# A change to a kernel

A Trainium2 kernel in raw Bass. Each change is traced through the code before it is run; then its result is given, and at the end why.

## The inputs

From the reference program:

~~~python
D_MODEL = 1024
BATCH = 1
SEQ = 256
DEPTH = 2
CHUNK = 64
N_A_LAYERS = max(1, DEPTH // 2)
N_B_LAYERS = DEPTH - N_A_LAYERS
N_HEADS = 16
HEAD_DIM = D_MODEL // N_HEADS
Q_BLOCK = 128
CONV_K = 31
N_EXPERTS = 16
N_GROUPS = 4
EXPERTS_PER_GROUP = N_EXPERTS // N_GROUPS
TOP_K = 2
D_EXPERT = D_MODEL
MOE_BLOCK = 256
ALPHA = (2.0 * DEPTH) ** 0.25
BETA = (8.0 * DEPTH) ** -0.25
LN_EPS = 1e-5
kernel_name = "yoco_conformer_fox_grouped_moe_deepnorm"
_drawn_inputs = setup_inputs
def setup_inputs(seed: int = 0) -> dict:
    key = jax.random.key(seed)
    ks = jax.random.split(key, 32)
    D, H, F, E = D_MODEL, N_HEADS, D_EXPERT, N_EXPERTS
    f32 = jnp.float32
    def nrm(i, shape, scale):
        return jax.random.normal(ks[i], shape, f32) * scale
    w_kvf = jnp.concatenate([
        nrm(20, (D, D), D ** -0.5),
        nrm(21, (D, D), BETA * D ** -0.5),
        nrm(22, (D, H), 0.1 * D ** -0.5)], axis=1)
    return {
        "x": nrm(0, (BATCH, SEQ, D), 1.0),
        "c": nrm(1, (BATCH, D), 1.0),
        "w_ada": nrm(2, (DEPTH, D, 6 * D), 0.1 * D ** -0.5),
        "b_ada": nrm(3, (DEPTH, 6 * D), 0.01),
        "ln_mix_g": 1.0 + nrm(4, (DEPTH, D), 0.02),
        "ln_mix_b": nrm(5, (DEPTH, D), 0.02),
        "ln_ffn_g": 1.0 + nrm(6, (DEPTH, D), 0.02),
        "ln_ffn_b": nrm(7, (DEPTH, D), 0.02),
        "w_pw1": nrm(8, (N_A_LAYERS, D, 2 * D), D ** -0.5),
        "b_pw1": nrm(9, (N_A_LAYERS, 2 * D), 0.01),
        "w_dw": nrm(10, (N_A_LAYERS, CONV_K, 1, D), CONV_K ** -0.5),
        "b_dw": nrm(11, (N_A_LAYERS, D), 0.01),
        "conv_ln_g": 1.0 + nrm(12, (N_A_LAYERS, D), 0.02),
        "conv_ln_b": nrm(13, (N_A_LAYERS, D), 0.02),
        "w_pw2": nrm(14, (N_A_LAYERS, D, D), BETA * D ** -0.5),
        "b_pw2": nrm(15, (N_A_LAYERS, D), 0.01),
        "w_ada_kv": nrm(16, (D, 2 * D), 0.1 * D ** -0.5),
        "b_ada_kv": nrm(17, (2 * D,), 0.01),
        "w_kvf": w_kvf,
        "b_f": 1.0 + 4.0 * jax.random.uniform(ks[23], (H,), f32),
        "w_q": nrm(24, (N_B_LAYERS, D, D), D ** -0.5),
        "w_o": nrm(25, (N_B_LAYERS, D, D), BETA * D ** -0.5),
        "router_w": nrm(26, (D, E), D ** -0.5),
        "router_b": nrm(27, (E,), 0.01),
        "w_gate": nrm(28, (DEPTH, E, D, F), D ** -0.5),
        "w_up": nrm(29, (DEPTH, E, D, F), D ** -0.5),
        "w_down": nrm(30, (DEPTH, E, F, D), BETA * F ** -0.5),
    }
def setup_inputs(seed=0):
    import zlib
    import numpy as np
    out = dict(_drawn_inputs(seed))
    spreads = {}
    factors = {'b_pw1': 3.617, 'conv_ln_g': 3.615, 'b_ada_kv': 4.046}
    for name, (base, spread) in spreads.items():
        noise = np.random.default_rng([zlib.crc32(name.encode()), seed]).standard_normal(out[name].shape)
        drawn = base * np.exp(spread * noise) if base else spread * noise
        out[name] = __import__('jax').numpy.asarray(drawn.astype(out[name].dtype))
    for name, factor in factors.items():
        out[name] = (out[name] * factor).astype(out[name].dtype)
    return out
~~~

## The kernel

This version passes the check below. Parts that the changes do not touch are left out, as marked.

~~~python
import collections
import math
from contextlib import ExitStack
import concourse.bass as bass
from concourse import mybir
F32 = mybir.dt.float32
I32 = mybir.dt.int32
ALU = mybir.AluOpType
ACT = mybir.ActivationFunctionType
AX = mybir.AxisListType
P = 128
BANK = 512
# ... lines 13 to 17 left out
def trunk_kernel(nc, x, c, w_ada, b_ada, ln_mix_g, ln_mix_b, ln_ffn_g, ln_ffn_b,
# ... lines 19 to 21 left out
    DEPTH, E, D, F = w_gate.shape
    SEQ = x.shape[1]
    TAPS = w_dw.shape[1]
    HEADS = b_f.shape[0]
    HD = D // HEADS
    GROUPS, PER = 4, 4
    TT = SEQ // P
    KD = D // P
    KH = KD // 2
# ... lines 31 to 33 left out
    assert (D, F, TT, HD, E, DEPTH) == (1024, 1024, 2, 64, GROUPS * PER, 2)
    QUART = D // STRIPS
    NC = QUART // P
# ... lines 37 to 42 stand in the diff
    SHIFTED = SEQ + 4 * (FOURS - 1)
    ADA_G = 4
    L_ADA0_G0 = 0
    L_PW1 = L_ADA0_G0 + ADA_G
    L_ADA0_G1 = L_PW1 + 4
    L_PW2 = L_ADA0_G1 + ADA_G
    L_ADA0_G2 = L_PW2 + 2
    L_ADAKV = L_ADA0_G2 + ADA_G
    L_MOE0 = L_ADAKV + ADA_G
    L_ADA1_G1 = L_MOE0 + 6 * E
    L_WK = L_ADA1_G1 + ADA_G
    L_WV = L_WK + 2
    L_ADA1_G0 = L_WV + 2
    L_WQ = L_ADA1_G0 + ADA_G
    L_WO = L_WQ + 2
    L_ADA1_G2 = L_WO + 2
    L_MOE1 = L_ADA1_G2 + ADA_G
# ... lines 60 to 62 left out
    BY_VECTOR = range(L_ADA1_G0, L_ADA1_G0 + ADA_G)
    home, earlier, due, opens = [], [], [], {}
# ... lines 65 to 76 left out
        earlier.append(None if i in opens else last_in.get(s))
# ... lines 78 to 104 left out
    with ctx:
        def sb(name, shape, dt=F32):
            return ctx.enter_context(nc.sbuf_tensor(name, shape, dt))
        def sem(name):
            return ctx.enter_context(nc.semaphore(name))
# ... lines 110 to 112 left out
        xs = sb("xs", [P, TT, D])
        hs = sb("hs", [P, TT, D])
        work = sb("work", [P, 7168 + KD * SEQ])
        hT = work[:, 7168:7168 + KD * SEQ].rearrange("p (k t) -> p k t", k=KD)
        rows = sb("rows", [P, BANK])
        colv = sb("colv", [P, KD, NROWS])
        cact = sb("cact", [P, KD])
# ... lines 120 to 123 left out
        ident = sb("ident", [P, P])
        before = sb("before", [P, P])
# ... lines 126 to 128 left out
        lncol = sb("lncol", [P, 8, KD])
        rescol = sb("rescol", [P, 4, KD])
        row_or_one = sb("row_or_one", [P, P])
        warm = sb("warm", [P, 1])
# ... lines 133 to 140 left out
        negm = sb("negm", [P, TT])
        stats = sb("stats", [P, TT, STRIPS, 6])
        mv = sb("mv", [P, TT, 2])
        rstd = sb("rstd", [P, TT])
# ... lines 145 to 206 left out
        rT = xs[:, :, :].rearrange("p t d -> p (t d)").rearrange("p (k t) -> p k t", k=KD)
# ... lines 208 to 214 left out
        PS = ctx.enter_context(nc.psum_tensor("PS", [P, 8, BANK], F32))
        B_GATE, B_UP, B_Y, B_M = 4, 5, 6, 7
# ... lines 217 to 234 left out
        rT_ready = sem("rT_ready")
# ... lines 236 to 255 left out
        n_half = sem("n_half")
        XT_begun = sem("XT_begun")
        x_kept = sem("x_kept")
        ada_done = sem("ada_done")
        ada_added = sem("ada_added")
        spread = sem("spread")
# ... lines 262 to 268 stand in the diff
        conv_summed = sem("conv_summed")
        conv_stacked = sem("conv_stacked")
        mean_done = sem("mean_done")
# ... lines 272 to 356 left out
        def by_chunk(a):
            return a.rearrange("s (h p k) -> s h k p", h=2, k=KH)
        def sums_chunks(t, h):
            tile = PS[:, 2 * h:2 * h + 2, QUART * t:QUART * (t + 1)]
            return tile.rearrange("s b (p k) -> s b p k", k=KH)
        def hs_chunks(t, h):
            tile = hs[:, t, h * HALF:(h + 1) * HALF]
            return tile.rearrange("s (k b p) -> s b p k", b=2, k=KH)
        def chunks(tile, t):
            return tile[:, t, :].rearrange("s (h k p) -> s h k p", h=2, k=KH)
        def stacks(i):
            tile = hflat[:, i * D:(i + 1) * D] if i < 2 else colrows
            return tile.rearrange("p (g m c) -> p g m c", g=4, c=32)
# ... lines 370 to 376 stand in the diff
        block = ctx.enter_context(nc.Block())
        @block.sync
        def _(sp):
            def load(index, source):
                if index in opens:
                    sp.wait_ge(logits_parted, 2 * opens[index] + 2)
                elif earlier[index] is not None:
# ... lines 384 to 407 left out
            sp.dma_start(cact[:, :], c.rearrange("o (p k) -> (o p) k", p=P)).then_inc(c_in, 16)
# ... lines 409 to 424 left out
        def _(pool):
            pool.memset(rows[:, :], 0.0).then_inc(rows_zeroed, 1)
            pool.wait_ge(rows_zeroed, 1)
            pool.memset(rows[ONE_ROW:ONE_ROW + 1, :], 1.0).then_inc(rows_zeroed, 1)
            pool.wait_ge(rows_zeroed, 2)
            pool.memset(ident[:, :], 0.0).then_inc(consts, 1)
# ... lines 431 to 458 left out
            pool.tensor_copy(row_or_one[:, :], ident[:, :]).then_inc(consts, 1)
# ... lines 460 to 462 left out
            for s in range(4):
                pool.tensor_copy(lane[32 * s:32 * s + 32, :], ident[32 * s:32 * s + 32, 32 * s:32 * s + 32]).then_inc(consts, 1)
# ... lines 465 to 467 left out
            pool.wait_ge(h_turned, 4)
# ... lines 469 to 483 left out
            def affine(to, gain, offset, scale, shift):
                pool.tensor_tensor(acol[:, to, 0, :], lncol[:, gain, :], mcol[:, scale[0], scale[1], :], ALU.mult).then_inc(acol_part, 1)
                pool.tensor_tensor(acol[:, to, 1, :], lncol[:, offset, :], mcol[:, scale[0], scale[1], :], ALU.mult).then_inc(acol_part, 1)
# ... lines 487 to 506 left out
            affine(OF_KV, FFN_G, FFN_B, (ROW_KV, 1), (ROW_KV, 0))
# ... lines 508 to 513 left out
        def _(act):
            def load_rows(row, src):
                act.dma_start(rows[row:row + src.shape[0], :], src).then_inc(rows_in, 16)
            for t in range(TT):
                act.dma_start(xs[:, t, :], x[0, t * P:(t + 1) * P, :]).then_inc(x_in, 16)
            act.wait_ge(c_in, 16)
            act.activation(cact[:, :], cact[:, :], ACT.Silu).then_inc(c_acted, 1)
            act.wait_ge(rows_zeroed, 2)
            for l in range(DEPTH):
# ... lines 523 to 529 stand in the diff
            for r in range(4):
                act.dma_start(brow[32 * r:32 * r + 1, :], b_pw2).then_inc(brow_in, 16)
            act.wait_ge(c_acted, 1)
            act.activation(warm[:, :], cact[:, 0:1], ACT.Sigmoid)
            turned = [0]
            def copy_hT(scale, shift, ready=None):
                if ready is not None:
                    act.wait_ge(acol_ready, ready)
                for b in (0, 2):
                    act.wait_ge(h_turned, 4 * turned[0] + b + 1)
# ... lines 540 to 546 stand in the diff
                cols[0] += 1
                act.wait_ge(col_done, cols[0])
                n = end - first
                act.activation(mcol[:, first:end, :, :].rearrange("p r v k -> p (r v k)").rearrange("p (r q j) -> p j q r", q=4, j=4),
                               PS[:, bank, 0:16 * n].rearrange("p (j q r) -> p j q r", j=4, q=4), ACT.Copy).then_inc(col_copied, 1)
            def keep_g2(l):
                act.wait_ge(g2_spread, l + 1)
                act.activation(g2b, PS[:, (7, 6)[l], BANK - QUART:BANK], ACT.Copy).then_inc(g2_kept, 1)
            norms = [0]
            def layer_norm_root(*columns_of):
                l, of_moe = divmod(norms[0] // TT, 2)
                if not of_moe:
                    act.wait_ge(y_ready, l + 1)
                    for t in range(TT):
                        act.activation(hs[:, t, :], PS[:, 2 * t:2 * t + 2, :].rearrange("p b n -> p (b n)"),
                                       ACT.Copy).then_inc(y_read, 1)
                for t in range(TT):
                    act.wait_ge(ln_var, norms[0] + 1)
                    act.activation(rstd[:, t:t + 1], mv[:, t, 1:2], ACT.Sqrt, bias=eps[:, 0:1]).then_inc(ln_sd, 1)
                    norms[0] += 1
                if norms[0] < 2 * TT * DEPTH:
# ... lines 568 to 591 stand in the diff
                def hidden_of(n, j):
                    act.wait_ge(gate_done, n)
                    act.activation(hh, gate_ps, ACT.Silu).then_inc(sil_ready, 1)
                    take_x(n + 1)
                    act.wait_ge(hh_turned, n)
                    act.activation(hhT_all[:, bass.ds(j * QUART, QUART)], hhT_ps, ACT.Copy).then_inc(hhT_kept, 1)
                def result_of(n, j):
                    act.wait_ge(hhT_kept, n + 1)
                    act.wait_ge(yb_copied, n)
                    act.activation(hhT.rearrange("p c s -> p (c s)"), hhT_all[:, bass.ds(j * QUART, QUART)],
                                   ACT.Copy).then_inc(hhT_copied, 1)
                act.wait_ge(routed, l + 1)
                take_x(act.snap(n_act) + 1)
                for e in range(E):
                    blocks = act.value_load(blocks_i[0:1, e:e + 1], min_val=1, max_val=MOST)
                    if e == 1 and l == 0:
                        copy_cols(B_UP, ROW_KV, ROW_KV + 1)
# ... lines 609 to 619 left out
            act.activation(colv[:, :, :], PS[:, 6, 0:KD * 40].rearrange("p (k r) -> p k r", r=40)[:, :, 0:NROWS],
                           ACT.Copy).then_inc(cols_copied, 1)
# ... lines 622 to 624 left out
            def copy_taps():
                act.wait_ge(taps_spread, 1)
                spread4 = PS[:, 7, 0:4 * 64].rearrange("p (g k m) -> p g k m", g=4, k=KD)
                act.activation(taps4[:, :, :, 0:FOURS - 1], spread4[:, :, :, 0:FOURS - 1], ACT.Copy).then_inc(taps_copied, 1)
                act.activation(taps4[0:96, :, :, FOURS - 1:FOURS], spread4[0:96, :, :, FOURS - 1:FOURS],
                               ACT.Copy).then_inc(taps_copied, 1)
            act.wait_ge(cols_copied, 1)
            for f in range(KD):
# ... lines 633 to 635 left out
                act.activation(SG[:, f % 2, :], PS[:, f % 4, SEQ:2 * SEQ], ACT.Sigmoid,
                               bias=colv[:, f, ROW_BB:ROW_BB + 1]).then_inc(sig_ready, 1)
                if f == 1:
# ... lines 639 to 647 stand in the diff
                if n >= SHIFTS:
                    act.wait_ge(shift_used, n - SHIFTS + 1)
                act.activation(shifted(n), PS[:, 5 + n % 3, 0:SHIFTED], ACT.Copy).then_inc(shift_copied, 1)
            def take_conv(i):
                f = CONV_PE[i]
                act.wait_ge(shift_used, 4 * (i + 1))
                act.activation(CV[:, f, :], PS[:, f % 4, 0:SEQ], ACT.Identity,
                               bias=colv[:, f, ROW_BDW:ROW_BDW + 1]).then_inc(conv_stacked, 1)
# ... lines 656 to 665 left out
            act.activation(crstd, PS[:, 6, 0:SEQ], ACT.Sqrt, scale=1.0 / D, bias=eps[:, 0:1]).then_inc(csd_ready, 1)
            for k in range(KD):
                act.wait_ge(cnorm_ready, k + 1)
                act.activation(hT[:, k, :], CV[:, k, :], ACT.Silu, bias=colv[:, k, ROW_LNB:ROW_LNB + 1],
                               scale=colv[:, k, ROW_LNG:ROW_LNG + 1]).then_inc(z_ready, 1)
# ... lines 671 to 675 left out
            for b in range(4):
                act.wait_ge(k_done, 1)
                act.activation(KT[:, 2 * b:2 * b + 2, :], PS[:, b, :].rearrange("p (k t) -> p k t", k=2),
                               ACT.Copy).then_inc(k_copied, 1)
            copy_cols(1, 4, 5)
            for kk in range(2):
                act.wait_ge(f_parted, kk + 1)
                act.activation(fparts[:, kk, :], PS[:, 2 + kk, 0:SEQ], ACT.Copy).then_inc(f_kept, 1)
            copy_hT(acol[:, OF_Q, 0, :], acol[:, OF_Q, 1, :], 3)
            act.wait_ge(fz_ready, 1)
            act.activation(fe, fe, ACT.Exp, scale=-1.0).then_inc(fe_ready, 1)
            act.wait_ge(fe_ready, 1)
            act.activation(fe, fe, ACT.Ln, bias=ones[:, 0:1]).then_inc(fln_ready, 1)
            def take_q(i):
                act.wait_ge(q_done, i + 1)
                act.activation(QT[:, i, :], PS[:, (i + 1) % 2, SEQ:2 * SEQ], ACT.Copy,
                               scale=float(HD) ** -0.5).then_inc(q_copied, 1)
            def probs(i):
# ... lines 694 to 696 left out
                for r in range(2):
                    for t in range(TT):
                        bank = 4 + 2 * (i % 2) + r
# ... lines 700 to 703 left out
            def take_pT(i):
# ... lines 705 to 707 left out
                act.activation(PRT[1], PS[:, 3, 0:3 * P], ACT.Copy).then_inc(pT_copied, 1)
            def take_o(i):
                act.wait_ge(o_done, i + 1)
                act.activation(QT[:, i, :], PS[:, i % 2, 0:SEQ], ACT.Copy).then_inc(o_copied, 1)
# ... lines 712 to 727 left out
            for t in range(TT):
                act.wait_ge(x_done, t + 1)
                act.dma_start(out[0, t * P:(t + 1) * P, :], xs[:, t, :]).then_inc(out_done, 16)
            act.wait_ge(out_done, 16 * TT)
        @block.tensor
        def _(pe):
# ... lines 734 to 743 left out
            def bias_rows(index, bank):
                pe.wait_ge(rows_in, ROWS)
                pe.wait_ge(ada_added, adas[0])
# ... lines 747 to 755 left out
            def ada_load(index, j, bank):
                if j == 2:
                    bias_rows(index, bank)
                arrived(index + j)
                for kk in range(2):
                    k = 2 * j + kk
                    for q in range(4):
                        last = pe.matmul(PS[32 * q:32 * q + 32, bank, :], cact[:, k:k + 1].to_broadcast([P, 32]),
                                         quarter(index + j, kk, 2)[:, q * BANK:(q + 1) * BANK],
                                         start=(k == 0), stop=(k == KD - 1), tile_position=(0, 32 * q),
                                         skip_group_check=True)
                        if kk == q == 0:
                            behind(last)
                if j < ADA_G - 1:
                    last.then_inc(half_free, 1)
                else:
                    last.then_inc(ada_done, 1)
                    owed[0] = 1
# ... lines 774 to 777 left out
            def spread_row(row, bank):
                n = spreads[0]
                if n >= 2:
                    pe.wait_ge(spread_used, n - 1)
                for i in range(2):
                    strip = slice(row(i) // 32 * 32, row(i) // 32 * 32 + 32)
                    last = pe.matmul(PS[:, bank + i, :], ident[strip, row(i):row(i) + 1].to_broadcast([32, P]), rows[strip, :],
                                     start=True, stop=True, tile_position=(strip.start, 0), skip_group_check=True)
                    if i == 0:
                        behind(last)
                last.then_inc(spread, 1)
                spreads[0] += 1
            def spread_g2(l):
                for q in range(STRIPS):
                    s, first, row = 2 + q // 2, QUART * (q % 2), 32 * (2 + q // 2) + 3 * l + 3
                    last = pe.matmul(PS[32 * q:32 * q + 32, (7, 6)[l], BANK - QUART:BANK],
                                     ident[32 * s:32 * s + 32, row:row + 1].to_broadcast([32, 32]),
                                     rows[32 * s:32 * s + 32, first:first + QUART], start=True, stop=True,
                                     tile_position=(32 * s, 32 * q), skip_group_check=True)
                last.then_inc(g2_spread, 1)
            def columns(bank, first, end):
                n = end - first
                for j in range(4):
                    last = pe.matmul(PS[:, bank, 4 * n * j:4 * n * (j + 1)].rearrange("p (q r) -> p q r", q=4), rows[:, j:BANK:4],
                                     ident[:, :].rearrange("p (q r) -> p q r", q=4)[:, :, first:end],
                                     start=True, stop=True, skip_group_check=True)
                    if j == 0:
                        behind(last)
                last.then_inc(col_done, 1)
# ... lines 807 to 829 stand in the diff
                        between()
                    arrived(index + h)
                    for kk in range(KH):
                        k = KH * h + kk
                        if chunk_ready is not None:
                            pe.wait_ge(chunk_ready, k + 1)
                        for t in range(TT):
                            for q in range(2):
                                last = pe.matmul(PS[:, banks + 2 * t + q, :], moving[:, k, t * P:(t + 1) * P],
                                                 quarter(index + h, kk, KH)[:, q * BANK:(q + 1) * BANK],
                                                 start=(k == 0 and not begun), stop=(k == KD - 1), skip_group_check=True)
# ... lines 841 to 844 left out
                last.then_inc(done, 1)
                owed[0] = 1
            def project_T(index, banks, done, between=()):
                for h in range(2):
                    arrived(index + h)
                    for kk in range(KH):
                        k = KH * h + kk
                        for f in range(KD):
                            last = pe.matmul(PS[:, banks + f // 2, (f % 2) * SEQ:(f % 2 + 1) * SEQ],
                                             quarter(index + h, kk, KH)[:, f * P:(f + 1) * P], hT[:, k, :],
                                             start=(k == 0 and f % 2 == 0), stop=(k == KD - 1),
                                             skip_group_check=True)
                            if k == f == 0:
                                behind(last)
                    if h == 0:
                        last.then_inc(half_free, 1)
                        for rows in between:
                            rows()
                last.then_inc(done, 1)
# ... lines 864 to 870 stand in the diff
                                         rw[:, 2 * q:2 * q + 2, :].rearrange("p k e -> p (k e)"), hT[:, 2 * q + kk, :],
                                         start=True, stop=True, tile_position=(0, 32 * q), skip_group_check=True)
# ... lines 873 to 881 left out
                def residual():
                    pe.wait_ge(rT_ready, l + 1)
                    for t in range(TT):
                        for k in range(KD):
                            for half in range(2):
                                of = slice(64 * half, 64 * half + 64)
                                bank, at = 2 * (k // KH) + half, QUART * t + k % KH
                                pe.matmul(PS[:, bank, at:at + QUART - 3:KH], rT[of, k, t * P:(t + 1) * P], ident[of, of],
# ... lines 890 to 899 stand in the diff
                pe.matmul(PS[:, B_UP, E:2 * E], before[:, :], r_sel[:, 1, :], start=False, stop=True)
# ... lines 901 to 908 stand in the diff
                        for q in range(STRIPS):
                            last = pe.matmul(X_ps[SLOTS * q:SLOTS * (q + 1), :], G[:, t, :],
                                             hs[:, t, q * QUART:(q + 1) * QUART], start=(t == 0),
                                             stop=(t == TT - 1), tile_position=(0, SLOTS * q),
                                             skip_group_check=True)
# ... lines 914 to 916 left out
                def turn_x(n):
                    pe.wait_ge(X_copied, n + l)
                    for cc in range(NC):
                        last = pe.transpose(XT_ps[:, cc * P:(cc + 1) * P], Xg[:, cc * P:(cc + 1) * P], ident[:, :])
                    last.then_inc(X_turned, 1)
                def strips(load, h, rows, dst, signal):
                    arrived(load + h)
                    for kk in range(KH):
                        q, cc = divmod(KH * h + kk, NC)
                        for s in range(STRIPS):
                            last = pe.matmul(dst[SLOTS * s:SLOTS * (s + 1), :], rows[:, cc, SLOTS * q:SLOTS * (q + 1)],
                                             quarter(load + h, kk, KH)[:, QUART * s:QUART * (s + 1)],
                                             start=(h == 0 and kk == 0), stop=(h == 1 and kk == KH - 1),
# ... lines 930 to 943 left out
                def combine(n, closes=False):
                    pe.wait_ge(yb_copied, n)
                    pe.wait_ge(GWT_copied, n)
                    for t in range(TT):
                        for s in range(STRIPS):
                            last = pe.matmul(sums(t, s),
# ... lines 950 to 952 left out
                                      skip_group_check=True)
# ... lines 954 to 973 left out
                    strips(load + 4, 1, hhT, y_ps, down_done)
                pe.wait_ge(routed, l + 1)
# ... lines 976 to 983 stand in the diff
                        columns(B_UP, ROW_KV, ROW_KV + 1)
                        pe.wait_ge(col_copied, 3)
# ... lines 986 to 991 stand in the diff
                combine(pe.snap(m_pe) + 1, closes=True)
            n_pe = ctx.enter_context(pe.register("blocks_pe"))
# ... lines 994 to 997 left out
            ada_load(L_ADA0_G0, 0, 4)
            pe.wait_ge(consts, CONSTS)
            pe.wait_ge(x_in, 16 * TT)
            turn_h(lambda t, k: by_chunk(xs[:, t, :])[:, k // KH, k % KH, :])
            for j in range(1, ADA_G):
                if j == ADA_G - 1:
                    pe.wait_ge(colrows_in, COLROWS)
                    for k in range(KD):
                        last = pe.transpose(PS[:, 6, k * 40:k * 40 + NROWS], colrows[0:NROWS, k * P:(k + 1) * P],
                                            ident[0:NROWS, 0:NROWS])
                    last.then_inc(cols_turned, 1)
# ... lines 1009 to 1015 stand in the diff
                    for q in range(4):
                        for s in range(4):
                            of_shift = colv[:, :, s:TAPS:4]
                            last = pe.matmul(PS[32 * s:32 * s + 32, 7, 64 * q:64 * (q + 1)].rearrange("p (k m) -> p k m", k=KD)[:, :, 0:of_shift.shape[2]],
                                             ident[:, 32 * q:32 * q + 32], of_shift, start=True, stop=True,
                                             tile_position=(0, 32 * s), skip_group_check=True)
# ... lines 1022 to 1029 stand in the diff
                if f >= 4:
                    pe.wait_ge(u_ready, f - 3)
                if f % 2 == 0:
                    arrived(L_PW1 + f // 2)
# ... lines 1034 to 1039 stand in the diff
                        if g == k == 0:
                            behind(last)
                last.then_inc(u_mm, 1)
# ... lines 1043 to 1045 left out
            def shift_u(i):
                f = CONV_PE[i]
                pe.wait_ge(u_ready, f + 1)
                for q in range(4):
# ... lines 1050 to 1052 left out
                    for s in range(4):
                        last = pe.matmul(PS[32 * s:32 * s + 32, 5 + n % 3, 0:SHIFTED], ident[:, 32 * q:32 * q + 32],
                                         U[:, f, s:s + SHIFTED], start=True, stop=True, tile_position=(0, 32 * s),
                                         skip_group_check=True)
# ... lines 1057 to 1087 left out
            for t in range(TT):
                for q in range(2):
                    r = 32 * (2 * t + q)
                    pe.matmul(PS[:, 2 * t + q, :], ones[r:r + 1, :], brow[r:r + 1, q * BANK:(q + 1) * BANK],
                              start=True, stop=False, skip_group_check=True)
# ... lines 1093 to 1097 left out
            for j in range(2, ADA_G):
                ada_load(L_ADA0_G1, j, 4)
            project(L_PW2, 0, y_ready, chunk_ready=z_ready, begun=True)
            pe.wait_ge(ada_added, 2)
            spread_mod(0, 2, 4)
            ada(L_ADA0_G2, 6)
            pe.wait_ge(ada_added, 3)
            spread_g2(0)
            columns(7, 2, 4)
            turn_n(1)
            moe(L_MOE0, 0)
            for j in range(ADA_G - 1):
# ... lines 1110 to 1116 stand in the diff
                spread_ln(3, 0, 4)
            def sum_acc():
                pe.wait_ge(k_copied, 4)
                pe.wait_ge(acc_ready, 2)
                bias_rows(L_ADA1_G0, 0)
                for q in range(4):
                    last = pe.matmul(PS[32 * q:32 * q + 32, 0, :], ones[:, 0:32], acc[:, q * BANK:(q + 1) * BANK],
                                     start=False, stop=True, tile_position=(0, 32 * q), skip_group_check=True)
# ... lines 1125 to 1128 left out
            pe.wait_ge(ada_added, 6)
            columns(1, 4, 5)
            for kk in range(2):
                for q in range(4):
                    last = pe.matmul(PS[32 * q:32 * q + 32, 2 + kk, 0:SEQ], wf[:, 2 * q:2 * q + 2, :].rearrange("p k e -> p (k e)"),
                                     hT[:, 2 * q + kk, :], start=True, stop=True, tile_position=(0, 32 * q),
                                     skip_group_check=True)
# ... lines 1136 to 1140 left out
            pe.wait_ge(v_copied, 4)
            for t in range(TT):
                for kk in range(2):
# ... lines 1144 to 1156 stand in the diff
                    if i == PAIRS - 1 and k == KH - 1:
                        last.then_inc(half_free, 1)
                last.then_inc(q_done, 1)
# ... lines 1160 to 1163 left out
            for r in (0, HD):
                pe.matmul(PS[r:r + HEADS, 3, 0:P], ltok[:, 0, :], upto[:, :], start=True, stop=True,
                          tile_position=(0, r), skip_group_check=True)
                pe.matmul(PS[r:r + HEADS, 3, P:2 * P], ltok[:, 0, :], ones[:, :], start=True, stop=False,
                          tile_position=(0, r), skip_group_check=True)
                last = pe.matmul(PS[r:r + HEADS, 3, P:2 * P], ltok[:, 1, :], upto[:, :], start=False, stop=True,
                                 tile_position=(0, r), skip_group_check=True)
# ... lines 1171 to 1174 left out
            def scores(i):
# ... lines 1176 to 1178 left out
                for t in range(TT):
# ... lines 1180 to 1184 left out
                    for r in range(2):
                        h = slice(HD * r, HD * r + HD)
                        one = HD * r + 2 * i + r
                        last = pe.matmul(PS[:, 4 + 2 * (i % 2) + r, o:o + n], ident[h, one:one + 1].to_broadcast([HD, P]),
                                         nfc[h, 0:n], start=False, stop=True, tile_position=(HD * r, 0),
                                         skip_group_check=True)
# ... lines 1191 to 1228 left out
            pe.wait_ge(ada_added, 7)
# ... lines 1230 to 1236 left out
        def _(dve):
# ... lines 1238 to 1242 left out
            turned, adas, spreads, norms, ys = [0], [0], [0], [0], [0]
            def copy_hT(scale, shift, ready=None):
                if ready is not None:
                    dve.wait_ge(acol_ready, ready)
                for b in (1, 3):
                    dve.wait_ge(h_turned, 4 * turned[0] + b + 1)
# ... lines 1249 to 1255 stand in the diff
                dve.wait_ge(ada_done, adas[0])
                if adas[0] > 1:
                    dve.wait_ge(ada_added, adas[0] - 1)
                dve.scalar_tensor_tensor(out=rows[:, :], in0=PS[:, bank, :], scalar=lane[:, row:row + 1],
                                         in1=rows[:, :], op0=ALU.mult, op1=ALU.add).then_inc(ada_added, 1)
# ... lines 1261 to 1264 left out
            def with_row(bank, dst, src, op, done=None):
                row = spread_banks(bank)
                for t in range(TT):
                    last = dve.tensor_tensor(dst(t), src(t), row if done is not None else by_chunk(row), op)
                    if done is not None:
                        last.then_inc(done, 1)
                if done is None:
                    last.then_inc(spread_used, 1)
                    dve.wait_ge(spread_used, spreads[0])
            def keep_x(banks):
                x_of = lambda t: by_chunk(xs[:, t, :])
                with_row(banks[0], x_of, lambda t: chunks(hs, t), ALU.mult)
                with_row(banks[1], x_of, x_of, ALU.add)
            def close_sublayer(ada_next=None, done=None):
# ... lines 1279 to 1286 left out
                else:
                    row = spread_banks(4)
                    for t in range(TT):
                        dve.wait_ge(y_read, TT * l + t + 1)
                        last = dve.tensor_tensor(hs[:, t, :], hs[:, t, :], row, ALU.mult)
                    last.then_inc(spread_used, 1)
                    dve.wait_ge(spread_used, spreads[0])
                    for t in range(TT):
                        last = dve.scalar_tensor_tensor(out=xs[:, t, :], in0=xs[:, t, :], scalar=ALPHA, in1=hs[:, t, :],
                                                        op0=ALU.mult, op1=ALU.add)
                    link(last)
                    for t in range(TT):
                        for q in range(2):
                            last = dve.bn_stats(stats[:, t, q, :], xs[:, t, q * BANK:(q + 1) * BANK])
                link(last)
                for t in range(TT):
                    dve.bn_aggr(mv[:, t, :], stats[:, t, 0:parts_of, :].rearrange("p q s -> p (q s)")).then_inc(ln_var, 1)
                norms[0] += 2
                if ada_next is not None:
                    add_ada(*ada_next)
                dve.wait_ge(ln_sd, norms[0])
                link(dve.reciprocal(rstd[:, :], rstd[:, :]))
                if done is None:
                    dve.scalar_tensor_tensor(out=negm[:, :], in0=mv[:, :, 0], scalar=-1.0, in1=rstd[:, :],
# ... lines 1311 to 1324 stand in the diff
                                             PS[:, 0:STRIPS, QUART * t:QUART * (t + 1)], mv[:, t, 0:1], rstd[:, t:t + 1],
                                             ALU.subtract, ALU.mult)
                link(last)
                row = spread_banks(6)
                for t in range(TT):
                    last = dve.tensor_tensor(xs[:, t, :], xs[:, t, :], row, ALU.mult)
                last.then_inc(spread_used, 1)
                dve.wait_ge(spread_used, spreads[0])
                with_row(4, lambda t: xs[:, t, :], lambda t: xs[:, t, :], ALU.add, done)
            def ranks(rank, values, rows):
                n = values.shape[-1]
                mine = values.unsqueeze(3).to_broadcast([P, rows, n, n])
                others = values.unsqueeze(2).to_broadcast([P, rows, n, n])
                dve.tensor_tensor(r_gt[:, 0:rows], others, mine, ALU.is_gt)
                link(dve.tensor_tensor(r_ge[:, 0:rows], others, mine, ALU.is_ge))
                link(dve.tensor_tensor(r_ge[:, 0:rows], r_ge[:, 0:rows],
                                       lower[:, :, :].unsqueeze(1).to_broadcast([P, rows, n, n]), ALU.mult))
                link(dve.tensor_tensor(r_ge[:, 0:rows], r_ge[:, 0:rows], r_gt[:, 0:rows], ALU.max))
                link(dve.tensor_reduce(rank, r_ge[:, 0:rows], AX.X, ALU.add))
            def moe(l):
# ... lines 1345 to 1351 left out
                dve.tensor_tensor(r_ex[:, :, :], r_p[:, :, :], r_s[:, :].unsqueeze(2).to_broadcast([P, TT, E]),
                                  ALU.subtract).then_inc(lmax_ready, 1)
# ... lines 1354 to 1397 left out
                dve.tensor_tensor(place[1][:, :], place[1][:, :], place[0][:, :], ALU.subtract).then_inc(counted, 1)
# ... lines 1399 to 1436 left out
                def result_of(n):
                    for i in range(2):
                        last = dve.tensor_scalar(late[i][:, :], late[i][:, :], float(SLOTS), None, ALU.subtract)
# ... lines 1440 to 1454 left out
                dve.tensor_tensor(r_wn[:, :, :], r_wn[:, :, :], r_hit[:, :, :], ALU.subtract).then_inc(weighed, 1)
                dve.wait_ge(weighed, WEIGHED * l + 4)
                dve.tensor_reduce(share[1][:, :], r_wn[:, :, :], AX.X, ALU.add).then_inc(weighed, 1)
                for i in range(2):
                    dve.tensor_copy(late[i][:, :], place[i][:, :]).then_inc(weighed, 1)
# ... lines 1460 to 1466 stand in the diff
                    with dve.Fori(0, blocks):
                        hidden_of(dve.snap(n_dve) + 1)
# ... lines 1469 to 1480 left out
            dve.wait_ge(rows_in, ROWS)
            add_ada(1, 4)
# ... lines 1483 to 1578 left out
            for t in range(TT):
                for q in range(2):
                    dve.wait_ge(v_done, 1)
                    dve.tensor_copy(V[:, t, q * BANK:(q + 1) * BANK], PS[:, 4 + 2 * t + q, :]).then_inc(v_copied, 1)
# ... lines 1583 to 1590 left out
            dve.scalar_tensor_tensor(out=ltok, in0=fz, scalar=0.0, in1=fe, op0=ALU.min,
                                     op1=ALU.subtract).then_inc(logf_ready, 1)
# ... lines 1593 to 1648 left out
~~~

## The check

Each version is built for the chip and then run in the instruction-level simulator with its race detector on. The run must end, and the outputs must be finite and agree with the reference within bounds. A version can fail by a data race, a semaphore race, a deadlock, NaN or inf, wrong values, a read of memory that it has not written, or a refusal by the build. The simulator fills memory that was never written with NaN and refuses most reads of bytes that still belong to an earlier tile.

## Change 1, to the kernel above

~~~diff
--- before.py
+++ after.py
@@ -37,6 +37,7 @@
     assert HALF == BANK and SLOTS * STRIPS == P
     ROW_KV, MOD_ROWS = 7, 8
     BIAS_ROW, BIAS_KV, NORM_ROW, ONE_ROW = 8, 40, 72, 96
+    NORM_ROWS = (NORM_ROW, NORM_ROW + 32)
     ROW_BA, ROW_BB, ROW_BDW, ROW_LNG, ROW_LNB = range(TAPS, TAPS + 5)
     NROWS = TAPS + 5
     FOURS = (TAPS + 3) // 4
@@ -262,7 +263,9 @@
         spread_used = sem("spread_used")
         h_ready = sem("h_ready")
         h_turned = sem("h_turned")
-        hT_copied = sem("hT_copied")
+        hT_by_act = sem("hT_by_act")
+        hT_by_dve = sem("hT_by_dve")
+        rT_begun = sem("rT_begun")
         u_mm = sem("u_mm")
         sig_ready = sem("sig_ready")
         u_ready = sem("u_ready")
@@ -370,7 +373,7 @@
         CONSTS = 25
         COLROWS = 16 * 6
         ROUTER = 16 * 6
-        ROWS = 16 * 7
+        ROWS = 16 * 11
         MIX_G, MIX_B, FFN_G, FFN_B = 0, 2, 4, 6
         OF_FFN0, OF_KV, OF_Q, OF_FFN1 = range(4)
         COUNTED, WEIGHED = 4, 7
@@ -523,7 +526,8 @@
                 load_rows(BIAS_ROW + 12 * l, b_ada[l].rearrange("(r n) -> r n", n=BANK))
             load_rows(BIAS_KV, b_ada_kv.rearrange("(r n) -> r n", n=BANK))
             for n, w in enumerate((ln_mix_g, ln_mix_b, ln_ffn_g, ln_ffn_b)):
-                load_rows(NORM_ROW + 4 * n, w.rearrange("l (h n) -> (l h) n", n=BANK))
+                for h in range(2):
+                    load_rows(NORM_ROWS[h] + 2 * n, w[:, h * BANK:(h + 1) * BANK])
             for r, w in ((0, w_dw[0, 0:16, 0, :]), (16, w_dw[0, 16:TAPS, 0, :]), (ROW_BA, b_pw1.rearrange("o (r d) -> (o r) d", r=2)), (ROW_BDW, b_dw),
                          (ROW_LNG, conv_ln_g), (ROW_LNB, conv_ln_b)):
                 act.dma_start(colrows[r:r + w.shape[0], :], w).then_inc(colrows_in, 16)
@@ -540,7 +544,7 @@
                     for k in (2 * b, 2 * b + 1):
                         last = act.activation(hT[:, k, :], PS[:, b, (k % 2) * SEQ:(k % 2 + 1) * SEQ], ACT.Identity,
                                               bias=shift[:, k:k + 1], scale=scale[:, k:k + 1])
-                    last.then_inc(hT_copied, 1)
+                    last.then_inc(hT_by_act, 1)
                 turned[0] += 1
             cols = [0]
             def copy_cols(bank, first, end):
@@ -568,24 +572,28 @@
                     act.wait_ge(shift_ready, norms[0] // TT)
                     if of_moe:
                         for t in range(TT):
-                            last = act.activation(hs_chunks(t, 1), sums_chunks(t, 1), ACT.Identity, bias=negm[:, t:t + 1],
-                                                  scale=rstd[:, t:t + 1])
-                        last.then_inc(n_half, 1)
+                            act.activation(hs_chunks(t, 1), sums_chunks(t, 1), ACT.Identity, bias=negm[:, t:t + 1],
+                                           scale=rstd[:, t:t + 1]).then_inc(n_half, 1)
                         return
-                    act.activation(chunks(hs, 1)[:, 1], by_chunk(xs[:, 1, :])[:, 1], ACT.Identity, bias=negm[:, 1:2],
-                                   scale=rstd[:, 1:2]).then_inc(n_half, 1)
+                    for t in range(TT):
+                        act.activation(chunks(hs, t)[:, 1], by_chunk(xs[:, t, :])[:, 1], ACT.Identity, bias=negm[:, t:t + 1],
+                                       scale=rstd[:, t:t + 1]).then_inc(n_half, 1)
                     copy_cols(*columns_of)
                     if l == 0:
                         keep_g2(0)
             def moe(l):
+                def residual_T(chunks_of, done):
+                    for k in chunks_of:
+                        last = act.activation(rT[:, k, :], PS[:, k // 2, (k % 2) * SEQ:(k % 2 + 1) * SEQ], ACT.Identity,
+                                              bias=rescol[:, 2 + l, k:k + 1], scale=rescol[:, l, k:k + 1])
+                    last.then_inc(done, 1)
+                residual_T(range(2), rT_begun)
                 act.wait_ge(logits_parted, 2 * l + 1)
                 act.activation(parts[:, 0, :], PS[:, B_GATE, 0:SEQ], ACT.Copy).then_inc(parts_kept, 1)
                 act.wait_ge(lmax_ready, l + 1)
                 act.activation(r_ex[:, :, :], r_ex[:, :, :], ACT.Exp).then_inc(lexp_ready, 1)
-                for k in range(KD):
-                    last = act.activation(rT[:, k, :], PS[:, k // 2, (k % 2) * SEQ:(k % 2 + 1) * SEQ], ACT.Identity,
-                                          bias=rescol[:, 2 + l, k:k + 1], scale=rescol[:, l, k:k + 1])
-                last.then_inc(rT_ready, 1)
+                residual_T(range(2, KD), rT_ready)
+                act.activation(warm[:, :], cact[:, 0:1], ACT.Silu)
                 def take_x(n):
                     act.wait_ge(X_summed, n + l)
                     act.activation(Xg, X_ps, ACT.Copy).then_inc(X_copied, 1)
@@ -639,9 +647,9 @@
                     copy_taps()
                 if f == 4:
                     act.wait_ge(lncol_done, 1)
-                    norm_cols = PS[:, 5, 0:64].rearrange("p (j v h) -> p j v h", j=4, h=2)
-                    act.activation(lncol[:, :, :].rearrange("p v (h j) -> p j v h", h=2), norm_cols, ACT.Copy)
-                    act.activation(rescol[:, :, :].rearrange("p v (h j) -> p j v h", h=2), norm_cols[:, :, 0:4, :], ACT.Copy,
+                    norm_cols = PS[:, 5, 0:64].rearrange("p (j h v) -> p j h v", j=4, h=2)
+                    act.activation(lncol[:, :, :].rearrange("p v (h j) -> p j h v", h=2), norm_cols, ACT.Copy)
+                    act.activation(rescol[:, :, :].rearrange("p v (h j) -> p j h v", h=2), norm_cols[:, :, :, 0:4], ACT.Copy,
                                    scale=ALPHA).then_inc(lncol_in, 1)
             def take_shifted(n):
                 act.wait_ge(u_shifted, n + 1)
@@ -807,23 +815,28 @@
             def spread_mod(l, v, bank):
                 spread_row(lambda i: 32 * (2 * (v % 2) + i) + 1 + 3 * l + v // 2, bank)
             def spread_ln(n, l, bank):
-                spread_row(lambda i: NORM_ROW + 4 * n + 2 * l + i, bank)
+                spread_row(lambda i: NORM_ROWS[i] + 2 * n + l, bank)
             hs_turned = [0]
-            def turn_h(chunk):
-                n = hs_turned[0]
-                for b in range(4):
-                    for k in (2 * b, 2 * b + 1):
-                        for t in range(TT):
-                            last = pe.transpose(PS[:, b, (k % 2) * SEQ + t * P:(k % 2) * SEQ + (t + 1) * P],
-                                                chunk(t, k), ident[:, :])
-                    last.then_inc(h_turned, 1)
+            def turn_h(chunk, norms=None):
+                for t in range(TT):
+                    if norms is not None:
+                        of_sums = norms % 2 == 0
+                        pe.wait_ge(h_ready, TT * (norms - 1) + (TT if of_sums else t + 1))
+                        pe.wait_ge(n_half, TT * (norms - 1) + (TT if of_sums else t + 1))
+                    for k in range(KD):
+                        last = pe.transpose(PS[:, k // 2, (k % 2) * SEQ + t * P:(k % 2) * SEQ + (t + 1) * P],
+                                            chunk(t, k), ident[:, :])
+                        if t == TT - 1 and k % 2 == 1:
+                            last.then_inc(h_turned, 1)
                 hs_turned[0] += 1
             def turn_n(norms):
-                pe.wait_ge(h_ready, norms)
-                pe.wait_ge(n_half, norms)
-                turn_h(lambda t, k: hs[:, t, k * P:(k + 1) * P])
-            def h_there():
-                pe.wait_ge(hT_copied, 4 * hs_turned[0])
+                turn_h(lambda t, k: hs[:, t, k * P:(k + 1) * P], norms)
+            def h_there(k):
+                by = (hT_by_act, hT_by_dve)[k // 2 % 2]
+                pe.wait_ge(by, 2 * hs_turned[0] - 1 + k // KH)
+            def all_h_there():
+                h_there(KD - 3)
+                h_there(KD - 1)
             def project(index, banks, done, chunk_ready=None, moving=hT, between=None, begun=False):
                 for h in range(2):
                     if h == 1 and between is not None:
@@ -864,7 +877,7 @@
                 owed[0] = 1
             def moe(index, l):
                 pe.wait_ge(router_in, ROUTER)
-                h_there()
+                all_h_there()
                 for kk in range(2):
                     for q in range(4):
                         last = pe.matmul(PS[32 * q:32 * q + 32, (B_GATE, B_M)[kk], 0:SEQ],
@@ -890,10 +903,9 @@
                                           start=(t == 0 and k % KH == 0), stop=True, tile_position=(64 * half, 0),
                                           skip_group_check=True)
                 if l == 0:
-                    for j in range(ADA_G - 1):
-                        ada_load(L_ADAKV, j, B_GATE)
-                else:
-                    residual()
+                    pe.wait_ge(rT_begun, 1)
+                    for j in range(2):
+                        ada_load(L_ADAKV, j, 0)
                 pe.wait_ge(sel_ready, l + 1)
                 pe.matmul(PS[:, B_UP, 0:E], before[:, :], r_sel[:, 0, :], start=True, stop=True)
                 pe.matmul(PS[:, B_UP, E:2 * E], ones[:, :], r_sel[:, 0, :], start=True, stop=False)
@@ -901,8 +913,8 @@
                 pe.matmul(PS[:, B_M, 0:E], ones[:, :], r_sel[:, 0, :], start=True, stop=False)
                 pe.matmul(PS[:, B_M, 0:E], ones[:, :], r_sel[:, 1, :], start=False, stop=True).then_inc(pos_done, 1)
                 if l == 0:
-                    ada_load(L_ADAKV, ADA_G - 1, B_GATE)
-                    residual()
+                    for j in range(2, ADA_G):
+                        ada_load(L_ADAKV, j, 0)
                 def sum_x(n):
                     pe.wait_ge(G_built, n + l)
                     for t in range(TT):
@@ -976,8 +988,6 @@
                 pe.wait_ge(g2_kept, l + 1)
                 sum_x(pe.snap(n_pe) + 1)
                 turn_x(pe.snap(n_pe) + 1)
-                if l == 0:
-                    pe.wait_ge(ada_added, 4)
                 for e in range(E):
                     blocks = pe.value_load(blocks_i[0:1, e:e + 1], min_val=1, max_val=MOST)
                     if e == 1 and l == 0:
@@ -986,6 +996,10 @@
                     with pe.Fori(0, blocks):
                         hidden_of(pe.snap(n_pe) + 1, index + 6 * e)
                         pe.reg_add(n_pe, n_pe, 1)
+                    if e == 0:
+                        if l == 0:
+                            pe.wait_ge(ada_added, 4)
+                        residual()
                     with pe.Fori(0, blocks):
                         result_of(pe.snap(m_pe) + 1, index + 6 * e)
                         pe.reg_add(m_pe, m_pe, 1)
@@ -1009,7 +1023,6 @@
                 ada_load(L_ADA0_G0, j, 4)
             pe.wait_ge(ada_added, 1)
             columns(5, 1, 2)
-            h_there()
             for f in range(KD):
                 if f == 2:
                     pe.wait_ge(cols_copied, 1)
@@ -1022,8 +1035,9 @@
                     last.then_inc(taps_spread, 1)
                 if f == 3:
                     for j in range(4):
-                        last = pe.matmul(PS[:, 5, 16 * j:16 * (j + 1)], rows[:, j:BANK:4], ident[:, NORM_ROW:NORM_ROW + 16],
-                                         start=True, stop=True, skip_group_check=True)
+                        of_norms = ident[:, :].rearrange("p (q r) -> p q r", q=4)[:, 2:4, NORM_ROW % 32:NORM_ROW % 32 + 8]
+                        last = pe.matmul(PS[:, 5, 16 * j:16 * (j + 1)].rearrange("p (h v) -> p h v", h=2), rows[:, j:BANK:4],
+                                         of_norms, start=True, stop=True, skip_group_check=True)
                         if j == 0:
                             behind(last)
                     last.then_inc(lncol_done, 1)
@@ -1034,6 +1048,8 @@
                 tile = slot(L_PW1 + f // 2).rearrange("p (k v f) -> p k v f", k=KD, v=2)
                 for g in range(2):
                     for k in range(KD):
+                        if f == g == 0 and k % 2 == 0:
+                            h_there(k)
                         last = pe.matmul(PS[:, f % 4, g * SEQ:(g + 1) * SEQ],
                                          tile[:, k, g, (f % 2) * P:(f % 2 + 1) * P],
                                          hT[:, k, :], start=(k == 0), stop=(k == KD - 1), skip_group_check=True)
@@ -1110,7 +1126,7 @@
                 ada_load(L_ADA1_G1, j, 6)
             turn_n(2)
             ada_load(L_ADA1_G1, ADA_G - 1, 6)
-            h_there()
+            all_h_there()
             def ffn_rows():
                 pe.wait_ge(ada_added, 5)
                 spread_ln(2, 0, 6)
@@ -1144,13 +1160,14 @@
                     last = pe.matmul(PS[:, 7, t * HEADS:(t + 1) * HEADS], fparts[:, kk, t * P:(t + 1) * P],
                                      lane[:, kk * HEADS:(kk + 1) * HEADS], start=(kk == 0), stop=(kk == 1))
             last.then_inc(f_done, 1)
-            h_there()
             def query(i):
                 if i >= 5:
                     pe.wait_ge(o_copied, i - 4)
                 for k in range(KD):
                     if i == 0 and k % KH == 0:
                         arrived(L_WQ + k // KH)
+                    if i == 0 and k % 2 == 0:
+                        h_there(k)
                     last = pe.matmul(PS[:, (i + 1) % 2, SEQ:2 * SEQ],
                                      quarter(L_WQ + k // KH, k % KH, KH)[:, i * P:(i + 1) * P], hT[:, k, :],
                                      start=(k == 0), stop=(k == KD - 1), skip_group_check=True)
@@ -1249,7 +1266,7 @@
                     for k in (2 * b, 2 * b + 1):
                         last = dve.tensor_scalar(hT[:, k, :], PS[:, b, (k % 2) * SEQ:(k % 2 + 1) * SEQ],
                                                  scale[:, k:k + 1], shift[:, k:k + 1], ALU.mult, ALU.add)
-                    last.then_inc(hT_copied, 1)
+                    last.then_inc(hT_by_dve, 1)
                 turned[0] += 1
             def add_ada(row, bank):
                 adas[0] += 1
@@ -1311,14 +1328,12 @@
                                              op0=ALU.mult, op1=ALU.mult).then_inc(shift_ready, 1)
                     if of_moe:
                         for t in range(TT):
-                            last = dve.tensor_scalar(hs_chunks(t, 0), sums_chunks(t, 0), mv[:, t, 0:1], rstd[:, t:t + 1],
-                                                     ALU.subtract, ALU.mult)
-                        last.then_inc(h_ready, 1)
+                            dve.tensor_scalar(hs_chunks(t, 0), sums_chunks(t, 0), mv[:, t, 0:1], rstd[:, t:t + 1],
+                                              ALU.subtract, ALU.mult).then_inc(h_ready, 1)
                         return
-                    dve.tensor_scalar(chunks(hs, 1)[:, 0], by_chunk(xs[:, 1, :])[:, 0], mv[:, 1, 0:1], rstd[:, 1:2],
-                                      ALU.subtract, ALU.mult)
-                    dve.tensor_scalar(chunks(hs, 0), by_chunk(xs[:, 0, :]), mv[:, 0, 0:1], rstd[:, 0:1],
-                                      ALU.subtract, ALU.mult).then_inc(h_ready, 1)
+                    for t in range(TT):
+                        dve.tensor_scalar(chunks(hs, t)[:, 0], by_chunk(xs[:, t, :])[:, 0], mv[:, t, 0:1], rstd[:, t:t + 1],
+                                          ALU.subtract, ALU.mult).then_inc(h_ready, 1)
                     return
                 for t in range(TT):
                     last = dve.tensor_scalar(xs[:, t, :].rearrange("p (b n) -> p b n", b=STRIPS),
@@ -1460,7 +1475,7 @@
                 dve.wait_ge(weighed, WEIGHED * (l + 1))
                 take_xT(dve.snap(n_dve) + 1)
                 if l == 0:
-                    add_ada(ROW_KV, B_GATE)
+                    add_ada(ROW_KV, 0)
                 build_GW(dve.snap(m_dve) + 1)
                 for e in range(E):
                     blocks = dve.value_load(blocks_i[0:1, e:e + 1], min_val=1, max_val=MOST)
~~~

### Trace

**Step 1. Hunks in order.**
- `NORM_ROWS = (72, 104)`; norm parameters go to two row groups.
- `hT_copied` splits into `hT_by_act` and `hT_by_dve`; `rT_begun` is new.
- `ROWS` goes from 112 to 176; eight norm loads replace four.
- ACT `copy_hT` increments `hT_by_act`.
- ACT norm: `n_half` per t, for the PSUM form and the `xs` form. ACT `moe`: chunks 0 and 1 of `rT` come early, 2 to 7 later; a Silu write to `warm` is added.
- `lncol`/`rescol` copies view bank 5 as (j, h, v).
- `spread_ln`, `turn_h` (t outermost), `turn_n`, `h_there(k)`, `all_h_there`.
- PE `moe`: KV ada loads use bank 0; `residual()` moves after the first hidden loop of e = 0.
- The full `h_there()` goes before the PW1 loop and before `query`; waits per chunk replace it.
- Norm-column matmul uses two groups of eight.
- `all_h_there()` before K.
- DVE: `hT_by_dve`, `h_ready` per t, `add_ada(ROW_KV, 0)`.

**Step 2. Norm rows.** Two `b_ada` loads, one KV load and 4 × 2 norm loads make 11, and 11 × 16 = 176 = `ROWS`. The rows are 72..79 and 104..111. `BIAS_ROW` takes 8..31, `BIAS_KV` takes 40..43, `ONE_ROW` is 96, and the modulation rows sit at offsets 1 to 7 of each 32. None overlap. `spread_ln` reads strips 64 and 96, each with `tile_position=(strip.start, 0)`, into separate banks.

**Step 3. Norm columns.** `[:, 2:4, 8:16]` selects columns 72..79 and 104..111, so output column 16j + 8h + v matches `"p (j h v) -> p j h v"`. v = 2n + l, so MIX_G, MIX_B, FFN_G, FFN_B at 0, 2, 4, 6 hold, and `norm_cols[:, :, :, 0:4]` gives `rescol` its gains at 0, 1 and offsets at 2, 3. Layout agrees.

**Step 4. Norm counts.** Each of the three norms that is turned increments `h_ready` and `n_half` twice. `turn_n(1)` waits 1 then 2; `turn_n(2)` waits 4 at once; `turn_n(3)` waits 5 then 6. Does an early t = 0 transpose overwrite live PSUM? For odd norms the inputs are in `xs`, the y banks having been read through `y_read` before the statistics. For norm 2 the inputs are the sums in banks 0..3, and `TT if of_sums` demands both halves of both t first. That covers the hazard.

**Step 5. Transposes.** The increments come only at t = 1, odd k, so four per turn, one per bank in order 0, 1, 2, 3. A copier of bank b starts when PE has left that bank for good.

**Step 6. Split copy counts.** ACT copies banks 0 and 2, DVE 1 and 3. For n turns, `2 * n - 1 + k // KH` gives k = 0: ACT 2n−1; k = 2: DVE 2n−1; k = 4: ACT 2n; k = 6: DVE 2n. `all_h_there` uses k = 5 (ACT, 2n) and k = 7 (DVE, 2n). Counts are right, but each wait covers one bank only. The destination banks of the users therefore need a check.

**Step 7. PW1.** With f = g = 0 the destination is `PS[:, f % 4, ...]`, bank 0. Before its first matmul `h_there(0)` has seen ACT's copy of bank 0. Bank 1 is first written at f = 1, after waits at k = 2, 4, 6. Every bank has been read by then.

**Step 8. MoE 0.** ACT's first `residual_T` reads bank 0 after its own `copy_hT` waited for `h_turned`. It writes into `xs` through `rT`; are DVE's reads of `xs` over? `h_turned` follows PE's waits on `h_ready` for both t. PE then waits `rT_begun` ≥ 1 before loading bank 0, while ACT's later chunks read banks 1 to 3. DVE adds bank 0 after `ada_done`; PE waits `ada_added` ≥ 4, then `residual()` waits `rT_ready`. `residual()` precedes the e = 0 result loop, so its start flags come before any `combine`. No cycle: ACT's chunks 2..7 need only `lmax_ready`, and DVE's add needs only PE's loads, issued earlier. For l = 1, `rT_ready` ≥ 2 guards the banks. `warm` is private to ACT and `cact` was settled by `c_acted`.

**Step 9. Query.** PE now reaches this with no full wait before it:
`if i == 0 and k % 2 == 0: h_there(k)`
then `pe.matmul(PS[:, (i + 1) % 2, SEQ:2 * SEQ], ...)`.
For i = 0 the destination is bank 1, columns 256..511. At k = 0, `h_there(0)` waits for `hT_by_act`, which is ACT's copy of bank 0. Who still needs bank 1? DVE's `copy_hT` with b = 1 reads chunks 2 and 3, and chunk 3 lies at `(3 % 2) * SEQ`, columns 256..511. That is exactly the region the k = 0 matmul overwrites. DVE's wait arrives only at k = 2, after two matmuls.

**Step 10. Does another wait order it?** The turn for Q is in lines left out, but every `turn_h` uses banks 0..3, and ACT's `copy_hT(acol[:, OF_Q...], 3)` shows the copy is made. After the turn PE waits `v_copied` ≥ 4 and issues the f matmuls on bank 7. DVE's Q copy is in omitted lines. If it stood before the V copies, `v_copied` would order it, DVE being FIFO. ACT's printed order is Q copy, then `fz_ready`; the analogous DVE place is after the V copies, before `fz`, where `v_copied` says nothing about it. Printed `f_done` is an increment, not a PE wait. The removed `h_there()`, directly before `query`, was the printed line that covered it.

**Step 11. Consequence.** PE writing bank 1 against a VectorE read of the same bank and quadrants, unordered, is a collision: the Trainium skill's PSUM page says the hardware does not arbitrate and the reader mostly gets wrong data. Chunk 3 of `hT` could also be overwritten. A race detector would meet the unordered pair before the output comparison.

**Step 12. K.** `all_h_there()` precedes the K projection, which writes banks 0..3, so both copiers have finished. The fault is confined to `query(0)`.

**Step 13. Weighing.** Row layout, counts and the bank 0 reuse in the MoE close. The remaining fault is the first query matmul into bank 1 with only ACT's bank 0 copy awaited. The forecast is a data race on PSUM bank 1 between PE and DVE; the doubt is the unprinted position of DVE's Q copy.

Verdict before the run: it fails with a data race (chance of passing: 14 in 100).

### Result

The version failed with a data race.

~~~text
PsumBankConflict: PSUM bank conflict (core 0): PE WRITE(PS) and the earlier DVE READ(PS) both use PSUM bank 1, partitions 0-31, and nothing orders them: the earlier instruction is DVE instruction #727 and engine PE is only synchronized with DVE instructions through #724.
Prior Instruction I-12456 : DVE TensorScalarPtr out=[dt.float32@work_set+7936:[[9216, 128], [1, 256]]] in=[dt.float32@PS_set+768:[[4096, 128], [1, 256]], dt.float32@acol_set+35:[[64, 128], [1, 1]], dt.float32@acol_set+43:[[64, 128], [1, 1]]] op0=AluOpType.mult reverse0=False op1=AluOpType.add reverse1=False apply_transpose=False is_tensor_scalar_addr=False is_scalar_tensor_tensor=False is_tensor_tensor_scan=False negate_second_output=False  update:S[hT_by_dve]++1
Current Instruction I-7459 :  PE Matmult wait:S[hT_by_act]>=7 out=[dt.float32@PS_set+768:[[4096, 128], [1, 256]]] in=[dt.float32@work_set+7168:[[9216, 128], [1, 256]], dt.float32@ring_set+16384:[[36864, 128], [1, 128]]] start_tensor_calc=True stop_tensor_calc=False tile_size=(128, 128) tile_position=(0, 0) 
~~~

## Trying a fix

Step 9 found it: the matmul that waits `hT_by_act` >= 7 (2 * 4 - 1) writes bank 1, while DVE instruction #727 reads its columns 256..511; PE is synchronized only through #724. Before `query(0)` writes, `h_there(2)` must supply the `hT_by_dve` wait.

~~~diff
--- before.py
+++ after.py
@@ -1167,4 +1167,6 @@
                     if i == 0 and k % KH == 0:
                         arrived(L_WQ + k // KH)
+                    if i == 0 and k == 0:
+                        h_there(2)
                     if i == 0 and k % 2 == 0:
                         h_there(k)
~~~

At the fourth turn `h_there(2)` waits `hT_by_dve` >= 7, which counts DVE's copy of chunks 2 and 3, so bank 1 is free before the first write. `query(1)` writes bank 0, already covered. DVE's copy needs nothing from `query`, so no cycle is expected. The risk is a later fault that this one hid: attention, `turn_n(3)` or the second MoE's moved `residual()`. Their printed counts agree, which makes a pass likely. Chance of passing: 82 in 100.

The patched version passed the check.

The run confirms that the race in `query(0)` is gone and that no later fault shows in the check; the patched version was not run on a chip. The patch cures the fault. It takes away only the overlap of the `k = 0` and `k = 1` matmuls with DVE's copy of bank 1, which was the race itself, and leaves the wait at `k = 2` redundant. That DVE's copy needs nothing from `query`, and that the counts of attention and `turn_n(3)` agree, rested in part on left-out lines.

## Why change 1 failed

The deciding rule is in the message and in the Trainium skill's PSUM page: two engines' accesses to one bank and quadrant must be ordered. Before the change, the `h_there()` in front of `query` did this by waiting for `hT_copied` ≥ 4 × 4 = 16, all four banks copied. The page says the chip does not arbitrate and colliding readers mostly get wrong data, so wrong values are possible on a chip too (not run).

The trace in hindsight. The forecast was right, and for the real cause: Step 9 decided it, and the patched version passed.

Step 6, "each wait covers one bank only", is false: a threshold of 2n covers both banks of that engine, so `h_there(4)` covers banks 0 and 2. Step 11, "Chunk 3 of `hT` could also be overwritten", is false: the matmul writes only `PS`; the source of chunk 3 is at risk. Step 8, "DVE's add needs only PE's loads", leaves out program order: the add also stands behind `take_xT`; the run that passed shows no deadlock there.

Step 10 rested on left-out lines for the place of DVE's Q copy. The message settles that doubt: #727 is past #724, so `v_copied` did not order it.

To carry over. When one wait for all copies is split into waits per chunk, check for each matmul both the chunk it reads and the PSUM bank it writes; a wait that covers the operand need not cover the destination's earlier readers.
